# A change to a kernel

A Trainium2 kernel in raw Bass. Each change is traced through the code before it is run; then its result is given, and at the end why.

## The inputs

From the reference program:

~~~python
D_MODEL = 1024
BATCH = 1
SEQ = 1024
DEPTH = 1
GRID_W = 64
CTX_LEN = 256
LN_EPS = 1e-5
DEEPNORM_ALPHA = (2.0 * DEPTH) ** 0.25
DEEPNORM_BETA = (8.0 * DEPTH) ** -0.25
SSD_EXPAND = 2
D_INNER = SSD_EXPAND * D_MODEL
SSD_HEAD_DIM = 64
SSD_HEADS = D_INNER // SSD_HEAD_DIM
SSD_GROUPS = 4
SSD_STATE = 128
SSD_CHUNK = 128
CONV_W = 5
CONV_CH = D_INNER + 2 * SSD_GROUPS * SSD_STATE
ATTN_HEAD_DIM = 64
ATTN_Q_HEADS = 16
ATTN_KV_HEADS = 4
GQA_GROUP = ATTN_Q_HEADS // ATTN_KV_HEADS
ATTN_WIDTH = ATTN_Q_HEADS * ATTN_HEAD_DIM
KV_WIDTH = ATTN_KV_HEADS * ATTN_HEAD_DIM
WINDOW = 128
ATTN_BLOCK = 128
ATTN_SCALE = ATTN_HEAD_DIM ** -0.5
ROPE_BASE = 10000.0
ROPE_AXIS_DIM = ATTN_HEAD_DIM // 2
N_IN = D_INNER + CONV_CH + 2 * SSD_HEADS + ATTN_WIDTH + 2 * KV_WIDTH + 2 * D_MODEL
N_EXPERTS = 16
EXPERT_FF = 1024
CAPACITY_FACTOR = 2
kernel_name = "hybrid_ssd_swa_ecmoe_dit_block"
~~~

The reference program's inputs, by name, type and shape:

~~~text
x: float32 [1, 1024, 1024]
c: float32 [1, 1024]
ctx: float32 [1, 256, 1024]
c_ctx: float32 [1024]
w_ada: float32 [1, 1024, 6144]
b_ada: float32 [1, 6144]
w_in: float32 [1, 1024, 8768]
conv_w: float32 [1, 5, 3072]
conv_b: float32 [1, 3072]
a_log: float32 [1, 2, 32]
dt_bias: float32 [1, 2, 32]
d_skip: float32 [1, 32]
ssd_norm_w: float32 [1, 2048]
attn_sink: float32 [1, 16]
w_ssd_br: float32 [1, 2048, 1024]
w_attn_br: float32 [1, 1024, 1024]
w_o: float32 [1, 1024, 1024]
b_o: float32 [1, 1024]
ln1_g: float32 [1, 1024]
ln1_b: float32 [1, 1024]
w_router: float32 [1, 1024, 16]
w_gate_up: float32 [1, 16, 1024, 2048]
w_down: float32 [1, 16, 1024, 1024]
ln2_g: float32 [1, 1024]
ln2_b: float32 [1, 1024]
~~~

## The kernel

This version passes the check below. Parts that the changes do not touch are left out, as marked.

~~~python
from contextlib import ExitStack
import numpy as np
import concourse.bass as bass
from concourse import mybir
ALU = mybir.AluOpType
ACT = mybir.ActivationFunctionType
AX_X = mybir.AxisListType.X
F32 = mybir.dt.float32
F32R = mybir.dt.float32r
U32 = mybir.dt.uint32
ds = bass.ds
P = 128
D = 1024
KT = D // P
SEQ = 1024
CTX = 256
TOK = CTX + SEQ
NCHUNK = TOK // P
CCHUNK = CTX // P
LCHUNK = SEQ // P
D_INNER = 2048
GROUPS = 4
STATE = 128
CONV_W = 5
CONV_CH = D_INNER + 2 * GROUPS * STATE
HEADS = 32
HPG = HEADS // GROUPS
PDIM = 64
QH = 16
KVH = 4
HD = 64
GRID_W = 64
WINDOW = 128
FF = 1024
EXPERTS = 16
CAP = 2 * SEQ // EXPERTS
EPS = 1e-5
# ... lines 38 to 41 left out
XBC0 = Z0 + D_INNER
DT0 = XBC0 + CONV_CH
Q0 = DT0 + 2 * HEADS
K0 = Q0 + QH * HD
V0 = K0 + KVH * HD
G0 = V0 + KVH * HD
BLANK = WINDOW
KV_LAT0 = CTX + BLANK
KV_TOK = KV_LAT0 + SEQ + BLANK
def shape_constants():
    i = np.arange(P)
    upper = (i[:, None] <= i[None, :]).astype(np.float32)
    inv = 10000.0 ** (-np.arange(0, HD // 2, 2, dtype=np.float32) / (HD // 2))
    t = np.arange(SEQ)
    row = (t // GRID_W).astype(np.float32)[:, None] * inv[None, :]
    col = (t % GRID_W).astype(np.float32)[:, None] * inv[None, :]
# ... lines 58 to 80 left out
class Stage:
    def __init__(self, nc, inputs, out, ctx):
        self.nc, self.x, self.out, self.ctx = nc, inputs, out, ctx
        self.sems = []
        self.credits, self.credit_lines = 0, self.scratch("credit_lines", [P, P])
    def sem(self, name):
        self.sems.append(self.nc.alloc_semaphore(name=name))
        return self.sems[-1]
# ... lines 89 to 92 left out
    def credit(self, pool, sems):
        for sem in sems:
            line = self.credits
            self.credits += 1
            pool.dma_start(self.credit_lines[line:line + 1, :], self.squares[line:line + 1, 0:P]).then_inc(sem, 16)
    def scratch(self, name, shape):
        return self.nc.dram_tensor(name, shape, F32).ap()
def own(stack, nc, name, shape, dtype=F32):
# ... lines 101 to 324 stand in the diff
    PAD = 2 + CTX + 4 + SEQ + 2
    W_OUT = PAD - 4
    with ExitStack() as st:
        squares = own(st, nc, "squares", [P, 5, P])
        cos, sin = own(st, nc, "cos", [P, SEQ]), own(st, nc, "sin", [P, SEQ])
        taps = own(st, nc, "conv_taps", [P, NX, CONV_W + 1])
# ... lines 331 to 335 left out
        wide = own(st, nc, "f_out", [P, 2, TOK])
        zeros = own(st, nc, "f_zeros", [P, BLANK])
# ... lines 338 to 343 stand in the diff
        ident, rotate = squares[:, 0, :], squares[:, 4, :]
        tables_in = s.sem("f_tables_in")
        w_in = [s.sem(f"f_w_in{b}") for b in range(2)]
        hi_made, w_free = s.sem("f_hi_made"), s.sem("f_w_free")
        used, acc_free = s.sem("f_w_used"), s.sem("f_acc_free")
# ... lines 349 to 354 stand in the diff
        wide_out = [s.sem(f"f_wide_out{b}") for b in range(2)]
        turned_out = [s.sem(f"f_turned_out{b}") for b in range(2)]
        zeros_made, blanks_out = s.sem("f_zeros_made"), s.sem("f_blanks_out")
# ... lines 358 to 363 stand in the diff
            with eng.Fori(0, n // 2) as i:
                for b in range(2):
                    step(2 * i + (f0 + b), b, kind, i + f0 // 2, 2 * i + (w0 + b))
        with nc.Block() as block:
            @block.sync
            def _(sp):
                sp.dma_start(squares[:], s.squares.rearrange("p (a q) -> p a q", q=P)[:, 0:5, :]).then_inc(tables_in, 16)
# ... lines 371 to 381 stand in the diff
                pe.wait_ge(tables_in, 64)
                def product(f, b, ctx, after_turn=False):
                    pe.wait_ge(w_free, f + 3)
                    pe.wait_ge(acc_free, f + 1)
                    if after_turn:
                        pe.wait_ge(ctx_turned, f + 1)
                    outs = [(cxt[:, b, 0:CTX], 0, CTX)] if ctx else []
# ... lines 389 to 396 left out
                def turn(f, b):
                    pe.wait_ge(wide_made, f + 3)
                    pe.wait_ge(tp_free, f + 1)
                    for c in range(NCHUNK):
                        at = cxt[:, b, CTX + c * P:CTX + c * P + P] if c < CCHUNK else tp[:, (c - CCHUNK) * P:(c - CCHUNK) * P + P]
                        mm = nc.tensor.transpose(at, wide[:, b, c * P:c * P + P], ident)
                    mm.then_inc(tp_full, 1)
# ... lines 404 to 422 left out
                with pe.Fori(1, NQ // 2) as i:
                    product(2 * i + NX, 0, False)
                    rotated(2 * i + (NX - 1), 1)
                    product(2 * i + (NX + 1), 1, False)
                    rotated(2 * i + NX, 0)
                for f in range(NX + NQ, NX + NQK, 2):
                    product(f, 0, True)
                    rotated(f - 1, 1)
                    product(f + 1, 1, True)
                    rotated(f, 0)
# ... lines 433 to 443 stand in the diff
                act.sem_inc(ctx_turned, 2)
                def split_hi(f, b, turn):
                    act.wait_ge(w_in[b], 16 * turn + 16)
                    act.wait_ge(used, f + 1)
                    nc.scalar.copy(whi[:, b], w[:, b]).then_inc(hi_made, 1)
                def turned_copy(f, b, turn):
                    act.wait_ge(tp_full, f + 1)
                    act.wait_ge(turned_out[b], 16 * turn + 16)
                    nc.scalar.copy(turned[:, b, 0:CTX], cxt[:, b, CTX:2 * CTX]).then_inc(ctx_turned, 1)
                    nc.scalar.copy(turned[:, b, CTX:TOK], tp[:]).then_inc(tp_free, 1)
                def evacuate(f, b, kind, turn, within):
                    act.wait_ge(used, f + 3)
                    if kind == "xbc":
# ... lines 457 to 464 left out
                        nc.scalar.activation(wide[:, b, CTX:TOK], conv[:, b, 4 + CTX:W_OUT], ACT.Silu,
                                             bias=tap[:, b, CONV_W:CS]).then_inc(wide_made, 1)
# ... lines 467 to 507 left out
            def _(dve):
# ... lines 509 to 511 left out
                def split_lo(f, b):
                    dve.wait_ge(hi_made, f + 1)
                    nc.vector.tensor_tensor(wlo[:, b], w[:, b], whi[:, b].bitcast(F32), ALU.subtract).then_inc(w_free, 1)
                def convolve(f, b, kind, turn, within):
                    split_lo(f + 1, 1 - b)
                    dve.wait_ge(wide_made, f + 1)
                    cut = slice(f, f + 1) if isinstance(f, int) else ds(f, 1)
# ... lines 519 to 539 left out
                split_lo(NX + 2, 0)
                rotate_in(NX, 0, 0)
                def keep_lo(n):
                    b, a = n % 2, CTX if n < NQ else 0
                    dve.wait_ge(qk_hi_made, n + 1)
                    nc.vector.tensor_tensor(qlo[:, b, a:TOK], wide[:, b, a:TOK], qhi[:, b, a:TOK].bitcast(F32),
                                            ALU.subtract).then_inc(qk_lo_made, 1)
                for n in range(1, NQK):
                    split_lo(NX + n + 2, n % 2)
# ... lines 549 to 557 stand in the diff
                pool.memset(zeros[:], 0.0).then_inc(zeros_made, 1)
                pool.wait_ge(zeros_made, 1)
                for part in (qkH, qkL):
                    for a in (CTX, KV_LAT0 + SEQ):
                        pool.dma_start(part[QH * HD:, a:a + BLANK].rearrange("(f p) t -> p f t", p=P),
                                       zeros[:].unsqueeze(1).to_broadcast([P, NQK - NQ, BLANK])).then_inc(blanks_out, 16)
                def store(f, b, kind, turn, within):
                    row = within * P
# ... lines 566 to 575 left out
                def store_split(n):
                    b, rows = n % 2, slice(n * P, n * P + P)
                    pool.wait_ge(qk_lo_made, n + 1)
                    for part, kept in ((qkH, qhi), (qkL, qlo)):
                        pool.dma_start(part[rows, KV_LAT0:KV_LAT0 + SEQ], kept[:, b, CTX:TOK].bitcast(F32)).then_inc(qk_out[b], 16)
                        if n >= NQ:
                            pool.dma_start(part[rows, 0:CTX], kept[:, b, 0:CTX].bitcast(F32)).then_inc(qk_out[b], 16)
                pairs(pool, "xbc", store)
                for n in range(NQK):
                    store_split(n)
                pairs(pool, "gate", store)
# ... lines 587 to 592 stand in the diff
                    pool.wait_ge(turned_out[b], 16 * NX // 2 + 16)
def project_t_stage(s, hi, lo, zT, vT, dtT):
# ... lines 595 to 597 left out
    with ExitStack() as st:
# ... lines 599 to 603 left out
        acc = bank(st, nc, "t_acc", [P, 8, 512])
        w_in = [s.sem(f"t_w_in{b}") for b in range(2)]
        hi_made, w_free = s.sem("t_hi_made"), s.sem("t_w_free")
        acc_full, acc_free = s.sem("t_acc_full"), s.sem("t_acc_free")
        rows_out = [s.sem(f"t_rows_out{j}") for j in range(STAGED)]
        zeros_made, zeros_out = s.sem("t_zeros_made"), s.sem("t_zeros_out")
        wv = s.x["w_in"][0].rearrange("(k p) n -> p k n", p=P)
        with nc.Block() as block:
            @block.sync
            def _(sp):
                with sp.Fori(0, NZ // 2) as i:
                    for b in range(2):
                        sp.wait_ge(w_free, 2 * i + (b + 1))
                        sp.dma_start(w[:, b], wv[:, :, ds(1024 * i + (Z0 + 512 * b), 512)]).then_inc(w_in[b], 16)
                sp.wait_ge(w_free, NZ + 1)
                sp.dma_start(w[:, 0, :, 0:VW], wv[:, :, V0:V0 + VW]).then_inc(w_in[0], 16)
                sp.dma_start(w[:, 0, :, VW:VW + DW], wv[:, :, DT0:DT0 + DW]).then_inc(w_in[0], 16)
            @block.tensor
            def _(pe):
                def product(u, b, tiles, t0, width):
# ... lines 624 to 645 left out
                def tile(n, j, turn, func, width, t):
                    act.wait_ge(acc_full, n + 1)
                    act.wait_ge(rows_out[j], 16 * turn)
                    nc.scalar.activation(rows[:, j, 0:width], acc[:, t % 8, 0:width], func).then_inc(acc_free, 1)
# ... lines 650 to 667 left out
            def _(dve):
                dve.sem_inc(w_free, 2)
                def split_lo(u, b, width):
                    dve.wait_ge(hi_made, u + 1)
                    nc.vector.tensor_tensor(wlo[:, b, :, 0:width], w[:, b, :, 0:width],
                                            whi[:, b, :, 0:width].bitcast(F32), ALU.subtract).then_inc(w_free, 1)
# ... lines 674 to 699 left out
def decay_stage(s, dtT, tabs, cumrow, logrow):
    nc = s.nc
    W = 2 * HEADS
    CUM, ECUM, DT, WX, DEC = range(5)
# ... lines 704 to 708 left out
        bias, alog = own(st, nc, "d_bias", [P, W]), own(st, nc, "d_alog", [P, W])
# ... lines 710 to 719 left out
        loaded, step, act_done = s.sem("d_loaded"), s.sem("d_step"), s.sem("d_act_done")
        sums_done, rows_done, copied, stored = s.sem("d_sums_done"), s.sem("d_rows_done"), s.sem("d_copied"), s.sem("d_stored")
# ... lines 722 to 744 left out
                def then(ins):
                    nonlocal done
                    done += 1
                    ins.then_inc(step, 1)
                    dve.wait_ge(step, done)
# ... lines 750 to 832 left out
        add = bank(st, nc, "s_add", [P, 2, D_INNER])
# ... lines 834 to 842 left out
            def _(sp):
                first_use = []
                for pair in PAIRS:
                    first_use += [c for c in pair if c not in first_use]
                for c in first_use:
                    sp.dma_start(xb[:, c], xbcT[c * P:c * P + P, 0:XB]).then_inc(loaded[c], 16)
                    sp.dma_start(weights[:, c], tabs[c, :, 3 * 2 * HEADS:].rearrange("p (k n) -> p k n", k=2)).then_inc(loaded[c], 16)
            @block.gpsimd
            def _(pool):
                for n, chunks in enumerate(PAIRS):
                    for d, c in enumerate(chunks):
                        pool.wait_ge(loaded[c], 32)
                        if n >= 2:
                            pool.wait_ge(added, 2 * (n - 2) + d + 1)
                        nc.gpsimd.tensor_tensor(heads(xw[:, d, n % 2]), heads(xb[:, c, 0:D_INNER]), column(c, WX, d), ALU.mult).then_inc(xw_made, 1)
# ... lines 858 to 884 left out
            def _(act):
                for n in range(CCHUNK, NCHUNK):
                    for d, c in enumerate(PAIRS[n]):
                        act.wait_ge(made, 2 * n + d + 1)
                        act.dma_start(before[d, c - CCHUNK], state[:, d, n % 2]).then_inc(kept[d][n % 2], 16)
                for d in range(2):
                    for b in range(2):
                        act.wait_ge(kept[d][b], 16 * LCHUNK // 2)
def scan_output_stage(s, xbcT, xbcF, zT, tabs, cumrow, logrow, before, yT):
    nc = s.nc
    V = nc.vector
    G = GROUPS
    LANES = 4
# ... lines 898 to 901 left out
    NB = 3
    UNITS = LCHUNK * G
    ECUM, DT = 1, 2
# ... lines 905 to 919 left out
        part, pre = own(st, nc, "y_part", [P, 2, 2, 512]), own(st, nc, "y_pre", [P, 2, 512])
# ... lines 921 to 932 left out
        skip_made, sum_step, y_made, carrier = (s.sem(f"y_{n}") for n in ("skip_made", "sum_step", "y_made", "carrier"))
# ... lines 934 to 1164 left out
def attention_stage(s, qkH, qkL, vT, aF):
    nc = s.nc
    V = nc.vector
# ... lines 1168 to 1179 left out
    ENDS = [T for T in range(LAST) if T + 1 == LAST or TILES[T + 1][1] != TILES[T][1]]
# ... lines 1181 to 1187 left out
        ident = own(st, nc, "a_ident", [P, P])
# ... lines 1189 to 1200 left out
        cols, inverse = own(st, nc, "a_cols", [P, 2, QH, P]), own(st, nc, "a_inverse", [HD, QH, P])
# ... lines 1202 to 1205 left out
        tp = a_ps[0:QH, 0, 0:P]
# ... lines 1207 to 1212 left out
        scored, maxed, negated, turned = (s.sem(f"a_{n}") for n in ("scored", "maxed", "negated", "turned"))
# ... lines 1214 to 1217 left out
        divided, cols_out, carrier, sp_carrier = (s.sem(f"a_{n}") for n in ("divided", "cols_out", "carrier", "sp_carrier"))
# ... lines 1219 to 1479 left out
            def _(pool):
                G_ = nc.gpsimd
                G_.memset(k2[HD:P].bitcast(F32), 1.0).then_inc(k2_ones, 1)
                for j in range(QB):
                    G_.memset(q2[HD:P, j].bitcast(F32), 0.0).then_inc(q2_blank, 1)
def branch_stage(s, yT, aF, gF, mF):
    nc = s.nc
    V = nc.vector
# ... lines 1488 to 1492 left out
        ident = own(st, nc, "b_ident", [P, P])
# ... lines 1494 to 1498 left out
        ssq, mean, root = (own(st, nc, f"b_{n}", [P, 2]) for n in ("ssq", "mean", "root"))
        hi, lo = own(st, nc, "b_hi", [P, KW, HALF], F32R), own(st, nc, "b_lo", [P, KW, HALF], F32R)
# ... lines 1501 to 1504 left out
        part = own(st, nc, "b_part", [P, HALF])
        tp = bank(st, nc, "b_tp", [P, KY, P])
        acc = bank(st, nc, "b_acc", [P, 2, 2, 512])
        carrier = s.sem("b_carrier")
        const_in, w_in = s.sem("b_const_in"), s.sem("b_w_in")
# ... lines 1510 to 1513 left out
        y_free, squared, rooted, step, scaled, turned, full_made = (s.sem(f"b_{n}") for n in (
            "y_free", "squared", "rooted", "step", "scaled", "turned", "full_made"))
# ... lines 1516 to 1590 left out
                def split_lo(f, b):
                    dve.wait_ge(w_hi, f + 1)
                    V.tensor_tensor(wlo[:, b], w[:], whi[:, b].bitcast(F32), ALU.subtract).then_inc(w_split, 1)
# ... lines 1594 to 1670 left out
            def _(pool):
                s.credit(pool, m_out)
                for half in range(2):
                    with pool.Fori(0, FT // 2) as i:
                        for b in range(2):
                            pool.wait_ge(m_made, 2 * i + (half * FT + b + 3))
                            pool.dma_start(mF[ds(2 * P * i + P * b, P), half * HALF:half * HALF + HALF], m[:, b]).then_inc(m_out[b], 16)
                for b in range(2):
                    pool.wait_ge(m_out[b], 16 * FT + 16)
def residual_stage(s, mod, mF, h2T, affT, moe):
    nc = s.nc
    V = nc.vector
# ... lines 1683 to 1686 left out
        ident = own(st, nc, "r_ident", [P, P])
# ... lines 1688 to 1697 left out
        stats, mv, root = own(st, nc, "r_stats", [P, 2, 2, 6]), own(st, nc, "r_mv", [P, 2, 2]), own(st, nc, "r_root", [P, 2, 2])
# ... lines 1699 to 1701 left out
        acc = bank(st, nc, "r_acc", [P, 2, D])
        tp = bank(st, nc, "r_tp", [P, KT, P])
        const_in, rows_in, w_hi, w_split = s.sem("r_const_in"), s.sem("r_rows_in"), s.sem("r_w_hi"), s.sem("r_w_split")
        w_in, m_in, x_in = ([s.sem(f"r_{n}{b}") for b in range(2)] for n in ("w_in", "m_in", "x_in"))
        kept_out, h2_out = ([s.sem(f"r_{n}{b}") for b in range(2)] for n in ("kept_out", "h2_out"))
        m_hi, m_split, multiplied = s.sem("r_m_hi"), s.sem("r_m_split"), s.sem("r_multiplied")
        rows_made, x_scaled, base_made, gated, y_made, step = (s.sem(f"r_{n}") for n in ("rows_made", "x_scaled", "base_made", "gated", "y_made", "step"))
        squared, rooted, gain1, gain2, scaled1, scaled2 = (s.sem(f"r_{n}") for n in ("squared", "rooted", "gain1", "gain2", "scaled1", "scaled2"))
        x1_made, x1_kept, h2_made, turned, cols_made, routed, logits_kept = (s.sem(f"r_{n}") for n in (
            "x1_made", "x1_kept", "h2_made", "turned", "cols_made", "routed", "logits_kept"))
# ... lines 1712 to 1716 left out
                def load_w(n):
                    sp.dma_start(w[:, n % 2], s.x["w_o"][0].rearrange("(k p) n -> p k n", p=P)[:, :, WP * n:WP * n + WP]).then_inc(w_in[n % 2], 16)
# ... lines 1719 to 1722 left out
                def load_x(n):
                    if n >= 2:
                        sp.wait_ge(x_scaled, n - 1)
                    sp.dma_start(x[:, n % 2], s.x["x"][0, n * P:n * P + P, :]).then_inc(x_in[n % 2], 16)
# ... lines 1727 to 1765 left out
                def turn(n):
                    pe.wait_ge(h2_made, n + 1)
                    if n >= 1:
                        pe.wait_ge(logits_kept, n)
                    for k in range(KT):
                        mm = nc.tensor.transpose(tp[:, k, :], h2[:, n % 2, k * P:k * P + P], ident[:])
                    mm.then_inc(turned, 1)
# ... lines 1773 to 1867 left out
                def then(ins):
                    nonlocal steps
                    steps += 1
                    ins.then_inc(step, 1)
                    dve.wait_ge(step, steps)
                def split_lo(n):
                    dve.wait_ge(m_hi, n + 1)
                    if n >= 2:
                        dve.wait_ge(multiplied, n - 1)
                    V.tensor_tensor(mlo[:, n % 2], m[:, n % 2], mhi[:, n % 2].bitcast(F32), ALU.subtract).then_inc(m_split, 1)
# ... lines 1878 to 1953 left out
def expert_stage(s, mod, affT, h2T, moe):
    nc = s.nc
    V = nc.vector
    ROUNDS = CAP // 8
    RAW, SPLIT = 8, 4
# ... lines 1959 to 1962 left out
    HALF = SEQ // 2
    RB = 3
    with ExitStack() as st:
        ident, reverse = own(st, nc, "e_ident", [P, P]), own(st, nc, "e_reverse", [P, P])
# ... lines 1967 to 1971 left out
        first, far, gap, token_f = (own(st, nc, f"e_{n}", [P, EXPERTS]) for n in ("first", "far", "gap", "token_f"))
# ... lines 1973 to 1985 left out
        tp = bank(st, nc, "e_tp", [P, KT, P])
# ... lines 1987 to 1991 left out
        w_in = [s.sem(f"e_w_in{j}") for j in range(RAW)]
# ... lines 1993 to 1996 left out
        y_out, scattered, carrier = s.sem("e_y_out"), s.sem("e_scattered"), s.sem("e_carrier")
        x_turned, x_hi, x_split = s.sem("e_x_turned"), s.sem("e_x_hi"), s.sem("e_x_split")
# ... lines 1999 to 2247 left out
def output_stage(s, moe):
    nc = s.nc
    V = nc.vector
    BATCHES = ((0, 2), (2, 5), (5, 8))
    LN_G, LN_B = range(2)
    with ExitStack() as st:
        rowv = own(st, nc, "o_rows", [P, 2, D])
        x, y = own(st, nc, "o_x", [P, LCHUNK, D]), own(st, nc, "o_y", [P, LCHUNK, D])
        stats, mv = own(st, nc, "o_stats", [P, LCHUNK, 2, 6]), own(st, nc, "o_mv", [P, LCHUNK, 2])
        inv, root, shift = (own(st, nc, f"o_{n}", [P, LCHUNK]) for n in ("inv", "root", "shift"))
# ... lines 2258 to 2260 left out
        measured, step, squared, rooted, shifted, normed, gained, made, stored = (s.sem(f"o_{n}") for n in (
# ... lines 2262 to 2310 left out
            def _(act):
                for k, (a, b) in enumerate(BATCHES):
                    act.wait_ge(squared, k + 1)
                    nc.scalar.activation(root[:, a:b], inv[:, a:b], ACT.Sqrt).then_inc(rooted, 1)
                    act.wait_ge(shifted, k + 1)
                    for n in range(a, b):
                        if n >= 4:
                            act.wait_ge(gained, n - 3)
                        nc.scalar.activation(n_ps[:, n % 4], x[:, n], ACT.Identity, scale=root[:, n:n + 1], bias=shift[:, n:n + 1]).then_inc(normed, 1)
            @block.gpsimd
            def _(pool):
                pool.wait_ge(rows_in, 32)
                for n in range(LCHUNK):
                    pool.wait_ge(gained, n + 1)
                    nc.gpsimd.tensor_tensor(y[:, n], y[:, n], rowv[:, LN_B], ALU.add).then_inc(made, 1)
def program(nc, inputs, out, constants):
    with ExitStack() as ctx:
        s = Stage(nc, inputs, out, ctx)
        s.squares, s.cosine, s.sine, s.masks, s.edges, s.lanes = (constants[n] for n in ("squares", "cosine", "sine", "masks", "edges", "lanes"))
        mod = s.scratch("mod", [2, 6 * D])
        xbcF, xbcT = s.scratch("xbcF", [CONV_CH, TOK]), s.scratch("xbcT", [TOK, CONV_CH])
        qkH, qkL = s.scratch("qkH", [(QH + KVH) * HD, KV_TOK]), s.scratch("qkL", [(QH + KVH) * HD, KV_TOK])
        gF = s.scratch("gF", [2 * D, SEQ])
        zT, vT = s.scratch("zT", [SEQ, D_INNER]), s.scratch("vT", [KV_TOK, KVH * HD])
        dtT = s.scratch("dtT", [TOK, 2 * HEADS])
        tabs, cumrow = s.scratch("tabs", [NCHUNK, P, 5 * 2 * HEADS]), s.scratch("cumrow", [LCHUNK, 2, 2 * HEADS, P])
        logrow = s.scratch("logrow", [LCHUNK, 2, 2 * HEADS, P])
        before = s.scratch("before", [2, LCHUNK, STATE, D_INNER])
        yT = s.scratch("yT", [SEQ, D_INNER])
        aF = s.scratch("aF", [QH * HD, SEQ])
# ... lines 2341 to 2351 stand in the diff
        states_stage(s, xbcT, tabs, before)
        scan_output_stage(s, xbcT, xbcF, zT, tabs, cumrow, logrow, before, yT)
        attention_stage(s, qkH, qkL, vT, aF)
        s.recycle()
        branch_stage(s, yT, aF, gF, mF)
        residual_stage(s, mod, mF, h2T, affT, moe)
        expert_stage(s, mod, affT, h2T, moe)
# ... lines 2359 to 2384 left out
~~~

## The check

Each version is built for the chip and then run in the instruction-level simulator with its race detector on. The run must end, and the outputs must be finite and agree with the reference within bounds. A version can fail by a data race, a semaphore race, a deadlock, NaN or inf, wrong values, a read of memory that it has not written, or a refusal by the build. The simulator fills memory that was never written with NaN and refuses most reads of bytes that still belong to an earlier tile.

## Change 1, to the kernel above

~~~diff
--- before.py
+++ after.py
@@ -101,224 +101,147 @@
     return stack.enter_context(nc.sbuf_tensor(name, shape, dtype))
 def bank(stack, nc, name, shape, dtype=F32):
     return stack.enter_context(nc.psum_tensor(name, shape, dtype))
-def adaln_stage(s, mod):
+def front_stage(s, hi, lo):
     nc = s.nc
-    NB = 2 * D // 512
+    V = nc.vector
+    BLOCKS = 2 * D // 512
+    NT = 4
+    TR = 3
+    ON_DVE = (2, 5, 8)
     with ExitStack() as st:
-        cond = own(st, nc, "cond", [P, 2, KT])
-        act_c = own(st, nc, "act_c", [P, 2, KT])
-        w = own(st, nc, "w_ada_t", [P, 2, KT, 512])
-        bias = own(st, nc, "b_ada_t", [2, 2 * D])
-        row = own(st, nc, "mod_row", [2, 2 * D])
-        acc = bank(st, nc, "mod_acc", [P, 2, 512])
-        cond_in, bias_in, silu_done = s.sem("cond_in"), s.sem("bias_in"), s.sem("cond_silu")
-        w_in = [s.sem(f"ada_w_in{b}") for b in range(2)]
-        w_free, acc_free = s.sem("ada_w_free"), s.sem("mod_acc_free")
-        stored = s.sem("mod_stored")
+        ident = own(st, nc, "n_ident", [P, P])
+        cond, act_c = own(st, nc, "n_cond", [P, 2, KT]), own(st, nc, "n_act_c", [P, 2, KT])
+        w = own(st, nc, "n_w", [P, BLOCKS, KT, 512])
+        bias, ones = own(st, nc, "n_bias", [1, 2 * D]), own(st, nc, "n_ones", [1, 2])
+        colm = own(st, nc, "n_cols", [P, 2, 2, KT])
+        x = own(st, nc, "n_x", [P, NCHUNK, D])
+        h = own(st, nc, "n_h", [P, TR, KT, P])
+        stats, mv = own(st, nc, "n_stats", [P, NCHUNK, 2, 6]), own(st, nc, "n_mv", [P, NCHUNK, 2])
+        inv, root = own(st, nc, "n_inv", [P, NCHUNK]), own(st, nc, "n_root", [P, NCHUNK])
+        tp = bank(st, nc, "n_tp", [P, TR, KT, P])
+        mod_ps = bank(st, nc, "n_mod_ps", [P, 2, KT, 2])
+        cond_in, bias_in, ident_in, silu_done, ones_made = (s.sem(f"n_{n}") for n in ("cond_in", "bias_in", "ident_in", "silu_done", "ones_made"))
+        w_in, x_in = [s.sem(f"n_w_in{b}") for b in range(BLOCKS)], [s.sem(f"n_x_in{n}") for n in range(NCHUNK)]
+        step, squared, rooted, normed, turned, mods_made, cols_made = (s.sem(f"n_{n}") for n in (
+            "step", "squared", "rooted", "normed", "turned", "mods_made", "cols_made"))
+        h_made, h_hi, lo_dve, lo_pool = (s.sem(f"n_{n}") for n in ("h_made", "h_hi", "lo_dve", "lo_pool"))
         wv = s.x["w_ada"][0].rearrange("(p k) n -> p k n", k=KT)
+        def tokens(n):
+            return slice(n * P, n * P + P)
+        def split_before(n):
+            on_dve = sum(j in ON_DVE for j in range(n))
+            return on_dve, n - on_dve
         with nc.Block() as block:
             @block.sync
             def _(sp):
+                def load_x(n):
+                    src = s.x["ctx"][0, tokens(n), :] if n < CCHUNK else s.x["x"][0, tokens(n - CCHUNK), :]
+                    sp.dma_start(x[:, n], src).then_inc(x_in[n], 16)
+                def load_w(b):
+                    sp.dma_start(w[:, b], wv[:, :, 512 * b:512 * b + 512]).then_inc(w_in[b], 16)
                 sp.dma_start(cond[:, 0, :], s.x["c"][0].rearrange("(p k) -> p k", k=KT)).then_inc(cond_in, 16)
                 sp.dma_start(cond[:, 1, :], s.x["c_ctx"].rearrange("(p k) -> p k", k=KT)).then_inc(cond_in, 16)
-                for r in range(2):
-                    sp.dma_start(bias[r:r + 1, :], s.x["b_ada"][:, 0:2 * D]).then_inc(bias_in, 16)
-                with sp.Fori(0, NB // 2) as i:
-                    for b in range(2):
-                        sp.wait_ge(w_free, 2 * i + b + 1)
-                        sp.dma_start(w[:, b], wv[:, :, ds(1024 * i + 512 * b, 512)]).then_inc(w_in[b], 16)
+                load_x(0)
+                load_w(0)
+                sp.dma_start(bias[:], s.x["b_ada"][:, 0:2 * D]).then_inc(bias_in, 16)
+                sp.dma_start(ident[:], s.squares[:, 0:P]).then_inc(ident_in, 16)
+                load_x(1)
+                load_x(2)
+                load_w(1)
+                load_x(3)
+                load_x(4)
+                load_w(2)
+                load_x(5)
+                load_w(3)
+                for n in range(6, NCHUNK):
+                    load_x(n)
             @block.scalar
             def _(act):
                 act.wait_ge(cond_in, 32)
                 nc.scalar.activation(act_c[:], cond[:], ACT.Silu).then_inc(silu_done, 1)
+                for n in range(NCHUNK):
+                    act.wait_ge(squared, n + 1)
+                    nc.scalar.activation(root[:, n:n + 1], inv[:, n:n + 1], ACT.Sqrt).then_inc(rooted, 1)
+                for n in range(NCHUNK):
+                    act.wait_ge(h_made, KT * n + KT)
+                    nc.scalar.copy(hi[:, :, tokens(n)], h[:, n % TR]).then_inc(h_hi, 1)
             @block.tensor
             def _(pe):
-                pe.sem_inc(w_free, 2)
+                def mods(b):
+                    pe.wait_ge(w_in[b], 16)
+                    for t in range(NT):
+                        kind, j = divmod(b * NT + t, KT)
+                        cols = slice(P * t, P * t + P)
+                        for k in range(KT):
+                            nc.tensor.matmul(mod_ps[:, kind, j, :], w[:, b, k, cols], act_c[:, :, k], start=(k == 0), stop=False)
+                        mm = nc.tensor.matmul(mod_ps[:, kind, j, :], bias[:, 512 * b + P * t:512 * b + P * t + P], ones[:], start=False, stop=True)
+                    mm.then_inc(mods_made, 1)
+                def turn(n):
+                    pe.wait_ge(normed, n + 1)
+                    if n >= TR:
+                        pe.wait_ge(h_made, KT * (n - TR + 1))
+                    for k in range(KT):
+                        mm = nc.tensor.transpose(tp[:, n % TR, k, :], x[:, n, k * P:k * P + P], ident[:])
+                    mm.then_inc(turned, 1)
                 pe.wait_ge(silu_done, 1)
-                with pe.Fori(0, NB // 2) as i:
-                    for b in range(2):
-                        pe.wait_ge(w_in[b], 16 * i + 16)
-                        pe.wait_ge(acc_free, 2 * i + b + 1)
-                        for k in range(KT):
-                            mm = nc.tensor.matmul(acc[0:2, b, :], act_c[:, :, k], w[:, b, k, :],
-                                                  start=(k == 0), stop=(k == KT - 1))
-                        mm.then_inc(w_free, 1)
+                pe.wait_ge(ones_made, 1)
+                pe.wait_ge(bias_in, 16)
+                pe.wait_ge(ident_in, 16)
+                for b in range(BLOCKS):
+                    mods(b)
+                    if b < TR:
+                        turn(b)
+                for n in range(TR, NCHUNK):
+                    turn(n)
             @block.vector
             def _(dve):
-                dve.sem_inc(acc_free, 2)
-                dve.wait_ge(bias_in, 32)
-                with dve.Fori(0, NB // 2) as i:
-                    for b in range(2):
-                        dve.wait_ge(w_free, 2 * i + b + 3)
-                        nc.vector.tensor_tensor(row[:, ds(1024 * i + 512 * b, 512)], acc[0:2, b, :],
-                                                bias[:, ds(1024 * i + 512 * b, 512)], ALU.add).then_inc(acc_free, 1)
+                def normalise(n):
+                    dve.wait_ge(x_in[n], 16)
+                    V.bn_stats(stats[:, n, 0, :], x[:, n, 0:512]).then_inc(step, 1)
+                    V.bn_stats(stats[:, n, 1, :], x[:, n, 512:1024]).then_inc(step, 1)
+                    dve.wait_ge(step, 4 * n + 2)
+                    V.bn_aggr(mv[:, n], stats[:, n]).then_inc(step, 1)
+                    dve.wait_ge(step, 4 * n + 3)
+                    V.tensor_scalar(inv[:, n:n + 1], mv[:, n, 1:2], EPS, None, ALU.add).then_inc(step, 1)
+                    dve.wait_ge(step, 4 * n + 4)
+                    V.reciprocal(inv[:, n:n + 1], inv[:, n:n + 1]).then_inc(squared, 1)
+                def centre(n):
+                    dve.wait_ge(rooted, n + 1)
+                    V.tensor_scalar(x[:, n], x[:, n], mv[:, n, 0:1], root[:, n:n + 1], ALU.subtract, ALU.mult).then_inc(normed, 1)
+                def modulate(n):
+                    which = 1 if n < CCHUNK else 0
+                    dve.wait_ge(turned, n + 1)
+                    if n >= TR:
+                        on_dve, on_pool = split_before(n - TR + 1)
+                        dve.wait_ge(lo_dve, on_dve)
+                        dve.wait_ge(lo_pool, on_pool)
+                    for k in range(KT):
+                        V.tensor_scalar(h[:, n % TR, k, :], tp[:, n % TR, k, :], colm[:, 1, which, k:k + 1], colm[:, 0, which, k:k + 1],
+                                        ALU.mult, ALU.add).then_inc(h_made, 1)
+                def keep_lo(n):
+                    dve.wait_ge(h_hi, n + 1)
+                    V.tensor_tensor(lo[:, :, tokens(n)], h[:, n % TR], hi[:, :, tokens(n)].bitcast(F32), ALU.subtract).then_inc(lo_dve, 1)
+                V.memset(ones[:], 1.0).then_inc(ones_made, 1)
+                for n in range(NCHUNK):
+                    normalise(n)
+                    if n >= 1:
+                        centre(n - 1)
+                centre(NCHUNK - 1)
+                dve.wait_ge(mods_made, BLOCKS)
+                V.tensor_scalar(colm[:, 1].rearrange("p r k -> p k r"), mod_ps[:, 1], 1.0, None, ALU.add).then_inc(cols_made, 1)
+                V.tensor_copy(colm[:, 0].rearrange("p r k -> p k r"), mod_ps[:, 0]).then_inc(cols_made, 1)
+                dve.wait_ge(cols_made, 2)
+                for n in range(NCHUNK):
+                    modulate(n)
+                    if n - 1 in ON_DVE:
+                        keep_lo(n - 1)
             @block.gpsimd
             def _(pool):
-                pool.wait_ge(acc_free, NB + 2)
-                pool.dma_start(mod[:, 0:2 * D], row[:]).then_inc(stored, 16)
-                pool.wait_ge(stored, 16)
-def norm_stage(s, mod, hi, lo):
-    nc = s.nc
-    DONE = 2 * D
-    with ExitStack() as st:
-        ident = own(st, nc, "ident1", [P, P])
-        colm = own(st, nc, "mod_cols", [P, 4, KT])
-        x = own(st, nc, "x_in", [P, 2, D])
-        xn = own(st, nc, "x_norm", [P, 2, D])
-        stats = own(st, nc, "ln_stats", [P, 2, 6])
-        mv = own(st, nc, "ln_mv", [P, 2])
-        rstd = own(st, nc, "ln_rstd", [P, 2])
-        carrier = s.sem("ln_carrier")
-        h = own(st, nc, "h_full", [P, 2, KT, P])
-        tp = bank(st, nc, "ln_tp", [P, 2, KT, P])
-        cond, act_c = own(st, nc, "cond2", [P, 2, KT]), own(st, nc, "act_c2", [P, 2, KT])
-        w = own(st, nc, "w_ada2", [P, 2, KT, 512])
-        bias, ones = own(st, nc, "b_ada2", [1, 2, 512]), own(st, nc, "ones2", [1, 2])
-        modrows = own(st, nc, "mod_rows", [4 * KT, P])
-        row = own(st, nc, "mod_row2", [2, 2, 512])
-        acc = bank(st, nc, "mod_acc2", [P, 2, 512])
-        cols_ps = bank(st, nc, "mod_cols_ps", [P, 512])
-        cond_in, silu_done, ones_made = s.sem("cond2_in"), s.sem("cond2_silu"), s.sem("ones2_made")
-        ada_in = [s.sem(f"ada2_w_in{b}") for b in range(2)]
-        ada_used, ada_kept, cols_turned = s.sem("ada2_used"), s.sem("ada2_kept"), s.sem("mod_cols_turned")
-        ada_out, ada_read = s.sem("ada2_out"), s.sem("ada2_read")
-        wv = s.x["w_ada"][0].rearrange("(p k) n -> p k n", k=KT)
-        ident_in, cols_in = s.sem("ident1_in"), s.sem("mod_cols_in")
-        x_in = [s.sem(f"x_in{b}") for b in range(2)]
-        x_free, turned = s.sem("x_free"), s.sem("x_turned")
-        var_ready, root_ready, chain = s.sem("ln_var"), s.sem("ln_root"), s.sem("ln_chain")
-        hi_ready = s.sem("h_hi_ready")
-        chain2 = s.sem("ln_chain2")
-        STEPS, STEPS2 = 5, 3
-        def staggered(eng, first, second):
-            def pair(n, b, turn, m):
-                first(n + 1, 1 - b, turn)
-                second(n, b, m)
-            first(0, 0, 0)
-            pair(0, 0, 0, 0)
-            pair(1, 1, 1, 0)
-            with eng.Fori(0, LCHUNK // 2 - 1) as i:
-                pair(2 * i + 2, 0, i + 1, 2)
-                pair(2 * i + 3, 1, i + 2, 2)
-            pair(NCHUNK - 2, 0, NCHUNK // 2 - 1, 2)
-            second(NCHUNK - 1, 1, 2)
-        with nc.Block() as block:
-            @block.sync
-            def _(sp):
-                sp.dma_start(ident[:], s.squares[:, 0:P]).then_inc(ident_in, 16)
-                for j, (r, part) in enumerate([(1, 0), (1, 1), (0, 0), (0, 1)]):
-                    sp.dma_start(modrows[KT * j:KT * j + KT, :],
-                                 mod[r:r + 1, part * D:part * D + D].rearrange("o (k p) -> (o k) p", p=P)).then_inc(cols_in, 16)
-                def load(src, t, b, n):
-                    sp.wait_ge(x_free, n + 1)
-                    sp.dma_start(x[:, b], src).then_inc(x_in[b], 16)
-                for t in range(CCHUNK):
-                    load(s.x["ctx"][0, t * P:t * P + P, :], t, t % 2, t)
-                sp.dma_start(cond[:, 0, :], s.x["c"][0].rearrange("(p k) -> p k", k=KT)).then_inc(cond_in, 16)
-                sp.dma_start(cond[:, 1, :], s.x["c_ctx"].rearrange("(p k) -> p k", k=KT)).then_inc(cond_in, 16)
-                with sp.Fori(0, LCHUNK // 2) as i:
-                    for b in range(2):
-                        load(s.x["x"][0, ds((2 * i + b) * P, P), :], None, b, 2 * i + b + CCHUNK)
-                        sp.wait_ge(ada_used, 2 * i + b + 1)
-                        sp.dma_start(w[:, b], wv[:, :, ds(1024 * i + (DONE + 512 * b), 512)]).then_inc(ada_in[b], 16)
-                        sp.dma_start(bias[:, b], s.x["b_ada"][:, ds(1024 * i + (DONE + 512 * b), 512)]).then_inc(ada_in[b], 16)
-            @block.vector
-            def _(dve):
-                dve.sem_inc(x_free, 2)
-                dve.memset(ones[:], 1.0).then_inc(ones_made, 1)
-                dve.wait_ge(cols_turned, 1)
-                turned_cols = cols_ps[:, 0:4 * KT].rearrange("p (j k) -> p j k", k=KT)
-                dve.tensor_scalar(colm[:, 1::2, :], turned_cols[:, 1::2, :], 1.0, None, ALU.add).then_inc(chain, 1)
-                dve.tensor_copy(colm[:, 0::2, :], turned_cols[:, 0::2, :]).then_inc(chain, 1)
-                def normalise(n, b, turn):
-                    at = 2 + STEPS * n
-                    def then(ins, k):
-                        ins.then_inc(chain, 1)
-                        dve.wait_ge(chain, at + k)
-                    dve.wait_ge(x_in[b], 16 * turn + 16)
-                    nc.vector.bn_stats(stats[:, 0, :], x[:, b, 0:512]).then_inc(chain, 1)
-                    then(nc.vector.bn_stats(stats[:, 1, :], x[:, b, 512:1024]), 2)
-                    dve.sem_inc(carrier, 1)
-                    then(nc.vector.bn_aggr(mv[:], stats[:]), 3)
-                    then(nc.vector.tensor_scalar(rstd[:, 0:1], mv[:, 1:2], EPS, None, ALU.add), 4)
-                    then(nc.vector.reciprocal(rstd[:, 1:2], rstd[:, 0:1]), 5)
-                    nc.vector.tensor_scalar(rstd[:, 0:1], rstd[:, 1:2], 1.0, None, ALU.mult).then_inc(var_ready, 1)
-                    dve.wait_ge(root_ready, n + 1)
-                    if not isinstance(n, int) or n > 1:
-                        dve.wait_ge(turned, n - 1)
-                    nc.vector.tensor_scalar(xn[:, b], x[:, b], mv[:, 0:1], rstd[:, 1:2],
-                                            ALU.subtract, ALU.mult).then_inc(x_free, 1)
-                    dve.wait_ge(x_free, n + 3)
-                def modulate(n, b, m):
-                    at = STEPS2 * n
-                    def then(ins, k):
-                        ins.then_inc(chain2, 1)
-                        dve.wait_ge(chain2, at + k)
-                    dve.wait_ge(turned, n + 1)
-                    if isinstance(n, int) and n == 0:
-                        dve.wait_ge(chain, 2)
-                    then(nc.vector.tensor_tensor(h[:, b], tp[:, b], colm[:, m + 1, :].unsqueeze(2).to_broadcast([P, KT, P]),
-                                                 ALU.mult), 1)
-                    then(nc.vector.tensor_tensor(h[:, b], h[:, b], colm[:, m, :].unsqueeze(2).to_broadcast([P, KT, P]),
-                                                 ALU.add), 2)
-                    dve.wait_ge(hi_ready, n + 1)
-                    cut = slice(n * P, n * P + P) if isinstance(n, int) else ds(n * P, P)
-                    then(nc.vector.tensor_tensor(lo[:, :, cut], h[:, b], hi[:, :, cut].bitcast(F32), ALU.subtract), 3)
-                staggered(dve, normalise, modulate)
-            @block.scalar
-            def _(act):
-                def take_root(n, b, turn):
-                    act.wait_ge(var_ready, n + 1)
-                    nc.scalar.activation(rstd[:, 1:2], rstd[:, 0:1], ACT.Sqrt).then_inc(root_ready, 1)
-                def round_off(n, b, m):
-                    act.wait_ge(chain2, STEPS2 * n + 2)
-                    cut = slice(n * P, n * P + P) if isinstance(n, int) else ds(n * P, P)
-                    nc.scalar.copy(hi[:, :, cut], h[:, b]).then_inc(hi_ready, 1)
-                    if m:
-                        act.wait_ge(ada_used, n + 1)
-                        act.wait_ge(ada_read, n - 1)
-                        nc.scalar.copy(row[:, b, :], acc[0:2, b, :]).then_inc(ada_kept, 1)
-                act.wait_ge(cond_in, 32)
-                nc.scalar.activation(act_c[:], cond[:], ACT.Silu).then_inc(silu_done, 1)
-                staggered(act, take_root, round_off)
-            @block.tensor
-            def _(pe):
-                pe.sem_inc(ada_used, 2)
-                pe.wait_ge(ident_in, 16)
-                pe.wait_ge(cols_in, 64)
-                nc.tensor.transpose(cols_ps[:, 0:4 * KT], modrows[:], ident[0:4 * KT, 0:4 * KT]).then_inc(cols_turned, 1)
-                def more_mod(j, b, i):
-                    pe.wait_ge(ada_in[b], 32 * i + 32)
-                    pe.wait_ge(ada_kept, j + 1)
-                    for k in range(KT):
-                        nc.tensor.matmul(acc[0:2, b, :], act_c[:, :, k], w[:, b, k, :], start=(k == 0), stop=False)
-                    nc.tensor.matmul(acc[0:2, b, :], ones[:], bias[:, b],
-                                     start=False, stop=True).then_inc(ada_used, 1)
-                def tile(n, b):
-                    pe.wait_ge(x_free, n + 3)
-                    for k in range(KT):
-                        mm = nc.tensor.transpose(tp[:, b, k, :], xn[:, b, k * P:k * P + P], ident[:])
-                    mm.then_inc(turned, 1)
-                for t in range(CCHUNK):
-                    tile(t, t % 2)
-                pe.wait_ge(silu_done, 1)
-                pe.wait_ge(ones_made, 1)
-                with pe.Fori(0, LCHUNK // 2) as i:
-                    for b in range(2):
-                        tile(2 * i + b + CCHUNK, b)
-                        more_mod(2 * i + b, b, i)
-            @block.gpsimd
-            def _(pool):
-                pool.sem_inc(ada_kept, 2)
-                pool.sem_inc(ada_read, 2)
-                with pool.Fori(0, LCHUNK // 2) as i:
-                    for b in range(2):
-                        j = 2 * i + b
-                        pool.wait_ge(ada_kept, j + 3)
-                        pool.dma_start(mod[:, ds(1024 * i + (DONE + 512 * b), 512)], row[:, b, :]).then_inc(ada_out, 16)
-                        pool.wait_ge(ada_out, 16 * j + 16)
-                        pool.sem_inc(ada_read, 1)
-def project_f_stage(s, hi, lo, xbcF, xbcT, qkH, qkL, gF):
+                for n in range(NCHUNK):
+                    if n not in ON_DVE:
+                        pool.wait_ge(h_hi, n + 1)
+                        nc.gpsimd.tensor_tensor(lo[:, :, tokens(n)], h[:, n % TR], hi[:, :, tokens(n)].bitcast(F32), ALU.subtract).then_inc(lo_pool, 1)
+def project_f_stage(s, mod, hi, lo, xbcF, xbcT, qkH, qkL, gF):
     nc = s.nc
     NX, NQK, NG = CONV_CH // P, (QH + KVH) * HD // P, 2 * D // P
     NQ = QH * HD // P
@@ -338,6 +261,9 @@
         turned = own(st, nc, "t_out", [P, 2, TOK])
         qhi, qlo = own(st, nc, "qk_hi", [P, 2, TOK], F32R), own(st, nc, "qk_lo", [P, 2, TOK], F32R)
         tap = own(st, nc, "conv_tap_cols", [P, 2, CONV_W + 1])
+        cond, act_c = own(st, nc, "f_cond", [P, KT]), own(st, nc, "f_act_c", [P, KT])
+        ada_w, ada_sum = own(st, nc, "f_ada_w", [P, 2, D]), own(st, nc, "f_ada_sum", [P, D])
+        ada_bias, ada_row, ones = own(st, nc, "f_ada_bias", [1, D]), own(st, nc, "f_ada_row", [1, D]), own(st, nc, "f_ones", [P, 1])
         lat = bank(st, nc, "f_lat", [P, 2, SEQ])
         cxt = bank(st, nc, "f_ctx", [P, 2, 2 * CTX])
         tp = bank(st, nc, "f_tp", [P, SEQ])
@@ -349,6 +275,9 @@
         conv_step, wide_made = s.sem("f_conv_step"), s.sem("f_wide_made")
         tp_full, tp_free = s.sem("f_tp_full"), s.sem("f_tp_free")
         ctx_turned = s.sem("f_ctx_turned")
+        cond_in, silu_done, ones_made = s.sem("f_cond_in"), s.sem("f_silu_done"), s.sem("f_ones_made")
+        ada_in, ada_bias_in = [s.sem(f"f_ada_in{b}") for b in range(2)], s.sem("f_ada_bias_in")
+        ada_step, ada_summed, ada_made, ada_out = s.sem("f_ada_step"), s.sem("f_ada_summed"), s.sem("f_ada_made"), s.sem("f_ada_out")
         rot_step = s.sem("f_rot_step")
         qk_hi_made, qk_lo_made = s.sem("f_qk_hi_made"), s.sem("f_qk_lo_made")
         qk_out = [s.sem(f"f_qk_out{b}") for b in range(2)]
@@ -358,6 +287,9 @@
         CS = CONV_W + 1
         wv = s.x["w_in"][0].rearrange("(k p) n -> p k n", p=P)
         NF = NX + NQK + NG
+        REST = 4
+        PARTS = REST * KT
+        wa = s.x["w_ada"][0].rearrange("(p k) n -> p k n", k=KT)
         def pairs(eng, kind, step):
             f0, n = {"xbc": (0, NX), "q": (NX, NQ), "k": (NX + NQ, NQK - NQ), "gate": (NX + NQK, NG - 2)}[kind]
             w0 = NQ if kind == "k" else 0
@@ -371,11 +303,36 @@
                 sp.dma_start(cos[:], s.cosine).then_inc(tables_in, 16)
                 sp.dma_start(sin[:], s.sine).then_inc(tables_in, 16)
                 sp.dma_start(taps[:], s.x["taps"]).then_inc(tables_in, 16)
-                for col, f0, n in ((XBC0, 0, NX), (Q0, NX, NQK), (G0, NX + NQK, NG)):
+                sp.dma_start(cond[:], s.x["c"][0].rearrange("(p k) -> p k", k=KT)).then_inc(cond_in, 16)
+                for col, f0, n in ((XBC0, 0, NX), (Q0, NX, NQK)):
                     with sp.Fori(0, n // 2) as i:
                         for b in range(2):
                             sp.wait_ge(w_free, 2 * i + (f0 + b + 1))
                             sp.dma_start(w[:, b], wv[:, :, ds(2 * P * i + (col + P * b), P)]).then_inc(w_in[b], 16)
+                def load_rest(j):
+                    c, k = divmod(j, KT)
+                    if j >= 2:
+                        sp.wait_ge(ada_step, j - 1)
+                    sp.dma_start(ada_w[:, j % 2], wa[:, k, (2 + c) * D:(3 + c) * D]).then_inc(ada_in[j % 2], 16)
+                    if k == 0:
+                        if c:
+                            sp.wait_ge(ada_made, c)
+                        sp.dma_start(ada_bias[:], s.x["b_ada"][:, (2 + c) * D:(3 + c) * D]).then_inc(ada_bias_in, 16)
+                def store_rest(c):
+                    sp.wait_ge(ada_made, c + 1)
+                    sp.dma_start(mod[0:1, (2 + c) * D:(3 + c) * D], ada_row[:]).then_inc(ada_out, 16)
+                for n in range(NG):
+                    sp.wait_ge(w_free, NX + NQK + n + 1)
+                    sp.dma_start(w[:, n % 2], wv[:, :, G0 + P * n:G0 + P * n + P]).then_inc(w_in[n % 2], 16)
+                    if n == 0:
+                        load_rest(0)
+                        load_rest(1)
+                    if n >= 1 and 2 * n + 1 < PARTS:
+                        load_rest(2 * n)
+                        load_rest(2 * n + 1)
+                    if n >= 5 and n % 4 == 1:
+                        store_rest(n // 4 - 1)
+                store_rest(REST - 1)
             @block.tensor
             def _(pe):
                 pe.sem_inc(used, 2)
@@ -433,11 +390,25 @@
                 product(NX + NQK, 0, False)
                 rotated(NX + NQK - 1, 1)
                 product(NX + NQK + 1, 1, False)
-                with pe.Fori(1, NG // 2) as i:
-                    for b in range(2):
-                        product(2 * i + (NX + NQK + b), b, False)
+                def sum_rest(c):
+                    pe.wait_ge(ada_step, KT * c + KT)
+                    if c:
+                        pe.wait_ge(ada_made, c)
+                    for half in range(2):
+                        mm = nc.tensor.matmul(tp[0:1, 512 * half:512 * half + 512], ones[:], ada_sum[:, 512 * half:512 * half + 512], start=True, stop=True)
+                    mm.then_inc(ada_summed, 1)
+                for n in range(2, NG):
+                    product(NX + NQK + n, n % 2, False)
+                    if n == 2:
+                        pe.wait_ge(ones_made, 1)
+                        pe.wait_ge(rot_step, 2 * NQK)
+                    if n >= 5 and n % 4 == 1:
+                        sum_rest(n // 4 - 1)
+                sum_rest(REST - 1)
             @block.scalar
             def _(act):
+                act.wait_ge(cond_in, 16)
+                nc.scalar.activation(act_c[:], cond[:], ACT.Silu).then_inc(silu_done, 1)
                 act.sem_inc(acc_free, 2)
                 act.sem_inc(wide_made, 2)
                 act.sem_inc(tp_free, 1)
@@ -549,9 +520,32 @@
                     rotate_in(NX + n, n % 2, n)
                     keep_lo(n - 1)
                 keep_lo(NQK - 1)
-                with dve.Fori(1, NG // 2) as i:
-                    split_lo(2 * i + (NX + NQK), 0)
-                    split_lo(2 * i + (NX + NQK + 1), 1)
+                def add_rest(j):
+                    c, k = divmod(j, KT)
+                    dve.wait_ge(ada_in[j % 2], 16 * (j // 2) + 16)
+                    if k == 0:
+                        if c:
+                            dve.wait_ge(ada_summed, c)
+                        nc.vector.tensor_scalar(ada_sum[:], ada_w[:, j % 2], act_c[:, k:k + 1], None, ALU.mult).then_inc(ada_step, 1)
+                    else:
+                        dve.wait_ge(ada_step, j)
+                        nc.vector.scalar_tensor_tensor(ada_sum[:], ada_w[:, j % 2], act_c[:, k:k + 1], ada_sum[:], ALU.mult, ALU.add).then_inc(ada_step, 1)
+                def make_row(c):
+                    dve.wait_ge(ada_summed, c + 1)
+                    dve.wait_ge(ada_bias_in, 16 * c + 16)
+                    if c:
+                        dve.wait_ge(ada_out, 16 * c)
+                    nc.vector.tensor_tensor(ada_row[:], tp[0:1, :], ada_bias[:], ALU.add).then_inc(ada_made, 1)
+                nc.vector.memset(ones[:], 1.0).then_inc(ones_made, 1)
+                dve.wait_ge(silu_done, 1)
+                for n in range(NG):
+                    if n >= 2:
+                        split_lo(NX + NQK + n, n % 2)
+                    add_rest(2 * n)
+                    add_rest(2 * n + 1)
+                    if n >= 5 and n % 4 == 1:
+                        make_row(n // 4 - 1)
+                make_row(REST - 1)
             @block.gpsimd
             def _(pool):
                 s.credit(pool, turned_out)
@@ -587,6 +581,7 @@
                 for b in range(2):
                     store(NF - 2 + b, b, "gate", NF // 2 - 1, NG - 2 + b)
                 pool.wait_ge(blanks_out, 64)
+                pool.wait_ge(ada_out, 16 * REST)
                 for b in range(2):
                     pool.wait_ge(qk_out[b], 16 * (NQK + NQK - NQ))
                     pool.wait_ge(wide_out[b], 16 * (NF - NQK) // 2)
@@ -2341,11 +2336,10 @@
         mF, h2T = s.scratch("mF", [D, SEQ]), s.scratch("h2T", [SEQ, D])
         affT = s.scratch("affT", [EXPERTS, SEQ])
         moe = s.scratch("moe", [SEQ, D])
-        adaln_stage(s, mod)
         with ExitStack() as st:
             hi, lo = own(st, nc, "h_hi", [P, KT, TOK], F32R), own(st, nc, "h_lo", [P, KT, TOK], F32R)
-            norm_stage(s, mod, hi, lo)
-            project_f_stage(s, hi, lo, xbcF, xbcT, qkH, qkL, gF)
+            front_stage(s, hi, lo)
+            project_f_stage(s, mod, hi, lo, xbcF, xbcT, qkH, qkL, gF)
             project_t_stage(s, hi, lo, zT, vT, dtT)
         s.recycle()
         decay_stage(s, dtT, tabs, cumrow, logrow)
~~~

### Trace

1. The diff in order.
   - `adaln_stage` and `norm_stage` go. `front_stage` replaces them, with `n_*` SBUF buffers, PSUM `n_tp` and `n_mod_ps`, and 30 semaphores.
   - `project_f_stage` gains `mod`, `f_cond`, `f_act_c`, `f_ada_w` (2 slots), `f_ada_sum`, `f_ada_bias`, `f_ada_row`, `f_ones` and ten semaphores.
   - Its sync queue unrolls the gate loads and interleaves `load_rest` and `store_rest`.
   - Its tensor queue unrolls the gate products and adds `sum_rest`, which writes `tp[0:1]`.
   - Its scalar queue adds one Silu. Its vector queue adds `add_rest` and `make_row`. Its Pool queue adds a wait on `ada_out`.
   - `program` changes its calls to match.

2. Space in `front_stage`, bytes per partition.
   - `hi` and `lo` take 2*8*1280*4 = 81920.
   - The rest: ident 512, cond and act_c 128, w 65536, bias 8192, ones 8, colm 128, x 40960, h 12288, stats 480, mv 80, inv and root 80.
   - The total is 210312. The Trainium skill's SBUF page gives about 208 KiB usable, so it fits with about 2,500 bytes left.
   - PSUM: `n_tp` is 3*4096 = 12288 bytes, six whole banks. `n_mod_ps` is 128 bytes in the seventh.

3. Do the modulation columns come out right?
   - `divmod(b * NT + t, KT)` with b=0, t=0 gives kind 0, j 0. With b=2, t=0 it gives kind 1, j 0, which is column 1024, the scale part. With b=3, t=3 it gives kind 1, j 7.
   - `act_c[:, :, k]` has row 1 for the context, and `which = 1 if n < CCHUNK else 0` picks that row.
   - Groups in this bank are opened one after another. A `start` clears bits of the bank, not data, and each finished group is not added to again. The bias product uses a `[1,128]` stationary and a `[1,2]` moving operand, K=1 on both sides.

4. Normalising. `step` rises by 4 per tile.
   - For n=0 the waits are 2, 3, 4; for n=5 they are 22, 23, 24; for n=9 they are 38, 39, 40. Each equals the increments issued so far.
   - `centre(n)` waits `rooted >= n+1`, and `mv` was already awaited at `4 * n + 3`. The in-place write to `x` follows both `bn_stats` reads.

5. Are the three-deep rings of `h` and `tp` safe?
   - `turn(3)` waits `h_made >= 8`, all eight reads of slot 0. `turn(9)` waits 56, which covers tile 6 in slot 0.
   - `modulate(3)` calls `split_before(1)` = (0, 1), so it waits for Pool's tile 0.
   - `modulate(5)` waits (1, 2). `keep_lo(2)` was issued after `modulate(3)`.
   - `modulate(8)` waits (2, 4), and `keep_lo(5)` followed `modulate(6)`. `modulate(9)` waits (2, 5), Pool having done 0, 1, 3, 4, 6.
   - Each low-part increment follows `wait_ge(h_hi, n + 1)`, so the scalar copy of the old slot is covered too. There is no cycle here.

6. Operands in `front_stage`: Pool touches only SBUF, `h`, `hi` and `lo`. Each vector instruction has one PSUM input. `colm` is read after `dve.wait_ge(cols_made, 2)`. The DMAs are all awaited by some engine.

7. Constants for `project_f_stage`: NX = 3072/128 = 24, NQK = 1280/128 = 10, NG = 16. Gate unit n is f = 34+n, and PARTS = 32. The space total cannot be formed, as lines 331 to 335 are left out.

8. What does `w_free` hold?
   - The load of unit f waits f+1 and `product` waits `w_free, f + 3`. `split_lo` adds one.
   - The initial credit is in left-out lines. The first load needs at least 1 and the second at least 2. A product of f must follow the split of f, since it uses `wlo`. With f+1 splits done, a credit of 2 makes exactly f+3.
   - Before the gate loop, `split_lo(NX + n + 2, ...)` reaches n=9, unit 35. Gate units 0 and 1 are therefore already split, and the new loop starts its splits at n=2.

9. Vector queue by hand.
   - n=0: parts 0, 1. n=1: parts 2, 3. n=2: split 36, parts 4, 5. n=3: split 37, parts 6, 7. n=4: split 38, then `add_rest(8)`.
   - For j=8, `divmod(8, 8)` gives c=1, k=0, so `dve.wait_ge(ada_summed, c)` needs 1. Splits 0 to 38 are done, so `w_free` is 2+39 = 41.
   - Question: can `ada_summed` reach 1 at this point?

10. Tensor queue by hand.
    - n=2, 3, 4 run products 36, 37, 38. At n=5 the order is `product(NX + NQK + n, n % 2, False)` and only then `sum_rest(n // 4 - 1)`, that is `sum_rest(0)`.
    - Product 39 waits `w_free >= 42`. The 42nd count comes from `split_lo(39)`, which the vector queue issues at n=5, behind `add_rest(8)` and `add_rest(9)`.
    - The vector queue waits for `ada_summed` 1, the tensor queue for `w_free` 42, and each count is produced only past the other's wait. No other line increments `ada_summed`, so this is a closed cycle.

11. Sync queue at the same place.
    - At n=4, `load_rest(8)` issues the slab, then c=1, k=0 leads to `sp.wait_ge(ada_made, c)` with 1.
    - `ada_made` first rises in `make_row(0)`, at vector n=5, after `split_lo(39)`.
    - That split waits `hi_made >= 40`, whose scalar copy waits for unit 39's `w_in`. The load of unit 39 is sync n=5, behind the blocked wait. This is a second, independent cycle, which would remain even if the first did not exist.

12. Remaining places.
    - `load_rest(j)` waits `ada_step >= j-1`: j=2 waits 1, which frees slot 0, and j=7 waits 6. These are sound.
    - `pe.wait_ge(rot_step, 2 * NQK)` depends on left-out increments and stays open. If it hung, the failure kind would be the same.
    - `make_row` reads one PSUM operand, `tp[0:1, :]`, after `ada_summed`, and the next `sum_rest` waits for `ada_made`.

13. Weighing: nothing in `front_stage` points to an earlier failure, and the early trips of the gate phase are ordered. The first part of the second modulation row then meets two circular waits fixed by program order on in-order queues, independent of timing. The only reservations are the unformed space total and the hidden `rot_step` counts. The forecast is that the run stops in the gate phase near n=4 and n=5, with the vector, tensor and sync queues waiting on each other.

Verdict before the run: it deadlocks (chance of passing: 3 in 100).

### Result

The version deadlocked.

~~~text
DeadlockException: Deadlock detected!
simulate(): machine quiescent with 6 timeline(s) still parked — deadlock:
  Core 0: DVE waits for PE, PE waits for DVE.
  The program has branches, so an instruction said to be still to come may never run.
  Core 0: DVE is stuck at I-2869 (TensorScalarPtr, kernel.py:529): f_ada_summed (Sem149) is 0 and must be >= 1. PE I-1859 (Matmult, kernel.py:398) would add 1, but comes 50 instructions after I-1808, where PE is stuck; 3 more instructions would add to it.
  Core 0: PE is stuck at I-1808 (EventSemaphore, just before kernel.py:350): f_w_free (Sem134) is 41 and must be >= 42. DVE I-2874 (TensorTensor, kernel.py:485) would add 1, but comes 3 instructions after I-2869, where DVE is stuck; 10 more instructions would add to it.
  Core 0: PL is stuck at I-17963 (FusedRegOps, just before kernel.py:569): f_acc_free (Sem136) is 40 and must be >= 41. ACT I-2618 (Activation, kernel.py:449) adds 1 on each pass of its loop, and ACT is stuck in that loop at I-17954; 3 more instructions would add to it.
  Core 0: SP is stuck at I-714 (DMACopy, kernel.py:320): f_ada_made (Sem150) is 0 and must be >= 1. DVE I-2883 (TensorTensor, kernel.py:538) would add 1, but comes 9 instructions after I-2869, where DVE is stuck; 3 more instructions would add to it.
  Core 0: ACT is stuck at I-17954 (FusedRegOps, just before kernel.py:419): f_w_in1 (Sem132) is 304 and must be >= 320. SP I-718 (DMACopy, kernel.py:326) would add 16, but comes 2 instructions after I-714, where SP is stuck; 5 more instructions would add to it.
~~~

## Trying a fix

Steps 9 to 11 found it: DVE waits at `add_rest(8)` for `f_ada_summed` 1, PE before product 39 for `f_w_free` 42, and SP for `f_ada_made` 1. Both `sum_rest(c)` and `make_row(c)` must run before unit 39's load, split and product, and likewise for later groups.

~~~diff
--- before.py
+++ after.py
@@ -403,5 +403,5 @@
                         pe.wait_ge(ones_made, 1)
                         pe.wait_ge(rot_step, 2 * NQK)
-                    if n >= 5 and n % 4 == 1:
+                    if n >= 4 and n % 4 == 0:
                         sum_rest(n // 4 - 1)
                 sum_rest(REST - 1)
@@ -542,8 +542,8 @@
                     if n >= 2:
                         split_lo(NX + NQK + n, n % 2)
+                    if n >= 4 and n % 4 == 0:
+                        make_row(n // 4 - 1)
                     add_rest(2 * n)
                     add_rest(2 * n + 1)
-                    if n >= 5 and n % 4 == 1:
-                        make_row(n // 4 - 1)
                 make_row(REST - 1)
             @block.gpsimd
~~~

At n=4 product 38 needs only split 38. Then `sum_rest(0)` finds `ada_step` 8, and `make_row(0)` raises `ada_made` before `add_rest(8)`, releasing the sync queue. At n=8 and n=12 the bias and the previous store were issued in earlier trips, so the order repeats. Counts and space are unchanged. The remaining risk is a value or access fault in this stage or a later one, possibly a reader of the unwritten parts of `mod`. Chance of passing: 83 in 100.

The patched version passed the check.

The run confirms that the patched order ends with values in bounds; the version was not run on a chip. The patch cures both cycles and keeps the interleaving. It gives up adding part 8 before row 0 is made, which the failed version's order asked for, and likewise at n=8 and n=12. Part 9 could never have come before that row: `load_rest(9)` stands behind the wait for `ada_made` in `load_rest(8)`, so `add_rest(9)` ahead of `make_row(0)` was a third cycle, which the patch removes too.

"needs only split 38" is false: `product` also waits for `acc_free`. The "must" holds only while the single buffers and the waits in `add_rest` and `load_rest` stand, and while part 8 comes ahead of unit 39 on the vector and sync queues.

## Why change 1 failed

The deciding rule comes from the code: on an in-order queue, a wait may not stand ahead of an increment that the engine it waits for needs first.

Before the change `more_mod` followed that rule. Its weights, bias, accumulator and row had two slots each, and the initial credits of 2 on `ada_used`, `ada_kept` and `ada_read` let each wait for a free slot reach back two units. The new `ada_sum` and `ada_bias` have one slot each, so the previous sum must be read before a new row's first part is added, and the previous row made before the new bias is loaded.

A chip would hang too (not run): the semaphores could never reach their values.

The trace in hindsight. The forecast was right, and by the reported cause. Steps 9 and 10 decided it, and two of the three waits of step 11's second cycle are in the message too, SP's for `f_ada_made` and ACT's for `f_w_in1`; DVE never reached the third, for `hi_made`. The patched version has neither cycle. Step 6 is false where it gives each vector instruction one PSUM input: `bn_stats`, `centre` and `keep_lo` have none, and what holds is at most one.

Step 8 inferred the `w_free` credit of 2 from the printed waits, its own lines being left out; the printed 41 confirms it. Step 12 left `rot_step` open; PE reached product 39, past the n=2 wait, so that count was met. Step 7 left the space total unformed; the program was built and ran, so it fitted. Step 13 found nothing in `front_stage` that pointed to an earlier failure; the run went past that stage, and the patched version, which leaves it as it was, passed.

To carry over. When a reduction is interleaved into an unrolled pipeline through a single-slot accumulator, find the trip where the next group's first part begins and check that the drain of the previous group does not stand behind work the waiting queue has yet to issue. Do the same for every single buffer the group reloads, here the bias.
